# A change to a kernel

A Trainium2 kernel in Tile. Each change is traced through the code before it is run; then its result is given, and at the end why.

## The inputs

From the reference program:

~~~python
D_MODEL = 1024
BATCH = 1
SEQ = 256
DEPTH = 2
GRID_W = 64
CTX_LEN = 256
ATTN_HEAD_DIM = 64
ATTN_HEADS = 8
ATTN_KV_HEADS = 2
ATTN_Q_PER_KV = ATTN_HEADS // ATTN_KV_HEADS
ATTN_WIDTH = ATTN_HEADS * ATTN_HEAD_DIM
ATTN_KV_WIDTH = ATTN_KV_HEADS * ATTN_HEAD_DIM
Q_BLOCK = 128
ROPE_THETA = 10000.0
ROPE_AXIS_DIM = ATTN_HEAD_DIM // 2
GLA_HEADS = 4
GLA_DK = 64
GLA_DV = 128
GLA_K_WIDTH = GLA_HEADS * GLA_DK
GLA_V_WIDTH = GLA_HEADS * GLA_DV
GLA_GATE_RANK = 16
GLA_GATE_TEMP = 16.0
GLA_CHUNK = 64
SGU_GROUPS = 4
SGU_CHUNK = 128
SGU_WIDTH = 512
SGU_GROUP_DIM = SGU_WIDTH // SGU_GROUPS
DEEPNORM_ALPHA = (2 * DEPTH) ** 0.25
DEEPNORM_BETA = (8 * DEPTH) ** -0.25
EPS = 1e-6
SPLIT_SIZES = (
    ATTN_WIDTH, ATTN_KV_WIDTH, ATTN_KV_WIDTH, ATTN_WIDTH,
    GLA_K_WIDTH, GLA_K_WIDTH, GLA_V_WIDTH, GLA_GATE_RANK, GLA_GATE_RANK,
    GLA_V_WIDTH,
    SGU_WIDTH, SGU_WIDTH, SGU_WIDTH,
    D_MODEL, D_MODEL, D_MODEL,
)
PROJ_WIDTH = sum(SPLIT_SIZES)
DN_HEADS = 4
def setup_inputs(seed=0):
    out = dict(first_inputs(seed))
    for name, value in second_inputs(seed + 1).items():
        if name != "x":
            out[name + "_2"] = value
    return out
def setup_inputs(seed=0):
    import zlib
    import numpy as np
    out = dict(_drawn_inputs(seed))
    spreads = {}
    factors = {'ctx': 8.0,
     'c_ctx': 8.0,
     'b_ada': 8.0,
     'attn_q_norm': 8.0,
     'attn_k_norm': 8.0,
     'gla_a2_f': 8.0,
     'gla_ab_f': 8.0,
     'gla_a2_b': 8.0,
     'gla_ab_b': 8.0,
     'gla_o_norm': 64.0,
     'sgu_ln_g': 22.149,
     'sgu_ln_b': 45.73,
     'sgu_b': 42.216,
     'w_br_attn': 7.467,
     'cf_conv_b_2': 5.345,
     'cf_ln_w_2': 3.674,
     'cf_ln_b_2': 8.0,
     'gate_b_2': 8.0,
     'dn_norm_w_2': 3.077}
    for name, (base, spread) in spreads.items():
        noise = np.random.default_rng([zlib.crc32(name.encode()), seed]).standard_normal(out[name].shape)
        drawn = base * np.exp(spread * noise) if base else spread * noise
        out[name] = __import__('jax').numpy.asarray(drawn.astype(out[name].dtype))
    for name, factor in factors.items():
        out[name] = (out[name] * factor).astype(out[name].dtype)
    return out
~~~

## The kernel

This version passes the check below. Parts that the changes do not touch are left out, as marked.

~~~python
import numpy as np
import concourse.bass as bass
import concourse.tile as tile
from concourse import mybir
F32 = mybir.dt.float32
F32R = mybir.dt.float32r
I32 = mybir.dt.int32
U8 = mybir.dt.uint8
AF = mybir.ActivationFunctionType
ALU = mybir.AluOpType
AX = mybir.AxisListType
PSUM = bass.MemoryType.PSUM
P = 128
D = 1024
KT = 8
EPS = 1e-6
ALPHA = float(4.0 ** 0.25)
A_Q, A_K, A_V, A_G = 0, 512, 640, 768
G_Q, G_K, G_V, G_A, G_G = 1280, 1536, 1792, 2304, 2336
S_U, S_V, S_G = 2848, 3360, 3872
M_A, M_G, M_S = 4384, 5408, 6432
Q2, K2, V2, Z_A, AB2, CF_V, CF_G, Z_B, GT2 = 0, 512, 1024, 1536, 2048, 2064, 2576, 3088, 3600
def plan():
# ... lines 24 to 27 left out
    for l in range(2):
        def att():
            for c0 in (A_K, A_Q, A_Q + 256):
                for kk in range(2):
                    keys.append(("mv", "w1", l, c0, kk))
        def sgu():
            for g in range(2):
                for kk in range(2):
                    keys.append(("mv", "w1", l, S_V + 256 * g, kk))
            for c0 in (S_U, S_G):
                for c in range(4):
                    keys.append(("st", "w1", l, c0 + 128 * c))
        def gla(g):
            keys.append(("st", "w1", l, G_K + 128 * g))
            for kk in range(2):
                keys.append(("mv", "w1", l, G_V + 256 * g, kk))
            keys.append(("st", "w1", l, G_Q + 128 * g))
        def gate(c0):
            for c in range(4):
                keys.append(("st", "w1", l, c0 + 128 * c))
        def branch(name, m0):
            for jj in range(4):
                keys.append(("br", name, l, jj))
                keys.append(("st", "w1", l, m0 + 256 * jj))
                keys.append(("st", "w1", l, m0 + 256 * jj + 128))
        att()
        sgu()
        gla(0)
        branch("bs", M_S)
        gate(A_G)
        gla(1)
        branch("ba", M_A)
        gate(G_G)
        branch("bg", M_G)
        for n in ((4, 5) if l == 0 else ()):
            for kp in range(4):
                keys.append(("ada", 0, n, kp))
        for n in (range(6) if l == 0 else ()):
            for kp in range(4):
                keys.append(("ada", 1, n, kp))
        for g in range(4):
            for kk in range(2):
                keys.append(("mv", "wo", l, 256 * g, kk))
    for l in range(2):
        for base in (K2, V2, Q2, CF_V, CF_G, Z_A, Z_B):
            for c in range(4):
                keys.append(("st", "w2", l, base + 128 * c))
        for c in range(16):
            keys.append(("st", "w2", l, GT2 + 128 * c))
        for jj in range(4):
            keys.append(("br", "dn", l, jj))
            keys.append(("br", "cf", l, jj))
        for g in range(4):
            for kk in range(2):
                keys.append(("mv", "wo2", l, 256 * g, kk))
    return keys
PLAN = plan()
INDEX = {k: i for i, k in enumerate(PLAN)}
def piece(key, mats):
    if key[0] == "ada":
        _, l, n, kp = key
        w = mats["ada"][l][kp * 256:(kp + 1) * 256, n * 512:(n + 1) * 512]
        return w.reshape(2, P, 512).transpose(1, 0, 2).reshape(P, 1024)
    if key[0] == "st":
        _, name, l, c0 = key
        return mats[name][l][:, c0:c0 + P].reshape(8, P, P).transpose(1, 0, 2).reshape(P, 1024)
    if key[0] == "mv":
        _, name, l, c0, kk = key
        w = mats[name][l][kk * 512:(kk + 1) * 512, c0:c0 + 256]
        return w.reshape(4, P, 256).transpose(1, 0, 2).reshape(P, 1024)
    _, name, l, jj = key
    w = mats[name][l][:, jj * 256:(jj + 1) * 256]
    return w.reshape(4, P, 2, P).transpose(1, 2, 0, 3).reshape(P, 1024)
COLS = {}
def _cols():
    at = 0
    def put(name, n):
        nonlocal at
        COLS[name] = (at, n)
        at += n
    for l in range(2):
        put(("onorm", l), 1)
        put(("sgug", l), 4)
        put(("sgub", l), 4)
        put(("nw", l), 8)
        put(("qkvw", l), 60)
        put(("dnw", l), 1)
        put(("cfw", l), 124)
        put(("cfb", l), 4)
        put(("cflw", l), 4)
        put(("cflb", l), 4)
        put(("gb", l), 16)
        put(("dt", l), 8)
        put(("al", l), 8)
    put("c", 16)
    return at
NCOL = _cols()
class Builder:
    def __init__(self, nc, tc, io):
        self.nc, self.tc, self.io = nc, tc, io
        self.n = 0
    def nm(self, s):
        self.n += 1
        return f"{s}_{self.n}"
    def t(self, pool, shape, dt=F32, tag=None, bufs=None):
        kw = {"tag": tag}
        if bufs is not None:
            kw["bufs"] = bufs
        return pool.tile(shape, dt, name=self.nm(tag), **kw)
    def big(self, shape, dt=F32):
        return self.bigp.tile(shape, dt, name=self.nm("big"), tag="big")
    def ps(self, shape=(P, 512)):
        return self.psX.tile(list(shape), F32, name=self.nm("px"), tag="px")
    def psg(self, shape=(P, 512)):
        return self.psG.tile(list(shape), F32, name=self.nm("pg"), tag="pg")
    def split(self, h, l, src):
        self.nc.scalar.copy(h, src)
        self.nc.vector.tensor_tensor(l, src, h.bitcast(F32), ALU.subtract)
    def mm(self, out, lhsT, rhs, start, stop):
        self.nc.tensor.matmul(out, lhsT, rhs, start=start, stop=stop)
    def mm3(self, out, lh, ll, rh, rl, start, stop):
        self.mm(out, lh, rh, start, False)
        self.mm(out, lh, rl, False, False)
        self.mm(out, ll, rh, False, stop)
    def tr(self, out, in_):
        k = in_.shape[0]
        self.nc.tensor.transpose(out, in_, self.ident[:k, :k])
    def urgent(self):
        return self.tc.high_priority(offset=3000)
    def weight(self, key, split=True):
        nc = self.nc
        with self.urgent():
            raw = self.t(self.wpool, [P, 1024], tag="raw", bufs=3)
            nc.sync.dma_start(raw, self.io["W"][INDEX[key]])
            h = self.t(self.wpool, [P, 1024], F32R, tag="wh")
            l = self.t(self.wpool, [P, 1024], F32R, tag="wl")
            self.split(h, l, raw)
        return h, l
    def rstd(self, pool, out, x, n):
        nc = self.nc
        sh = self.t(pool, [P, n], I32, tag="nw_s")
        nc.vector.tensor_scalar(sh, x.bitcast(I32), 1, None, ALU.logical_shift_right)
        yi = self.t(pool, [P, n], I32, tag="nw_i")
        nc.vector.tensor_scalar(yi, sh, -1.0, float(0x5f3759df), ALU.mult, ALU.add)
        xh = self.t(pool, [P, n], tag="nw_x")
        nc.vector.tensor_scalar(xh, x, -0.5, None, ALU.mult)
        y = yi.bitcast(F32)
        for it in range(3):
            a = self.t(pool, [P, n], tag="nw_a")
            nc.vector.tensor_tensor(a, y, y, ALU.mult)
            b = self.t(pool, [P, n], tag="nw_b")
            nc.vector.tensor_tensor(b, a, xh, ALU.mult)
            o = out if it == 2 else self.t(pool, [P, n], tag="nw_y")
            nc.vector.scalar_tensor_tensor(o, b, 1.5, y, ALU.add, ALU.mult)
            y = o
    def col(self, name):
        a, n = COLS[name]
        return self.cols[:, a:a + n]
    def gemm_st(self, key, t0, tn, width=P):
        h, l = self.weight(key)
        ps = self.psg()
        out = ps[:, :tn]
        for k in range(KT):
            self.mm3(out, h[:, k * P:(k + 1) * P], l[:, k * P:(k + 1) * P],
                     self.hTh[:, k, t0:t0 + tn], self.hTl[:, k, t0:t0 + tn], k == 0, k == KT - 1)
        return out
    def gemm_mv(self, keys, actT, tiles, evac):
        w = [self.weight(k) for k in keys]
        ah, al = actT
        for i in tiles:
            ps = self.psg()
            out = ps[:, :256]
            for k in range(KT):
                h, l = w[k // 4]
                rh = h[:, (k % 4) * 256:(k % 4 + 1) * 256]
                rl = l[:, (k % 4) * 256:(k % 4 + 1) * 256]
                sh = ah[:, k, i * P:(i + 1) * P]
                sl = al[:, k, i * P:(i + 1) * P]
                self.mm(out, sh, rh, k == 0, False)
                self.mm(out, sl, rh, False, False)
                self.mm(out, sh, rl, False, k == KT - 1)
            with self.urgent():
                evac(i, out)
    def build(self):
        nc, tc, io = self.nc, self.tc, self.io
        with tc.tile_pool(name="const", bufs=1) as cp, \
                tc.tile_pool(name="w", bufs=4) as wpool, \
                tc.tile_pool(name="small", bufs=4) as small, \
                tc.tile_pool(name="psG", bufs=2, space=PSUM) as psG, \
                tc.tile_pool(name="psX", bufs=6, space=PSUM) as psX:
            self.cp, self.wpool, self.small, self.psG, self.psX = cp, wpool, small, psG, psX
            con = cp.tile([P, 6 * P], F32, name="con")
            nc.scalar.dma_start(con, io["con"])
            self.ident, self.U1, self.L1, self.Us, self.Ls, self.ones = (con[:, i * P:(i + 1) * P] for i in range(6))
            self.mask = cp.tile([P, 7, P], U8, name="mask")
            self.cols = cp.tile([P, NCOL], F32, name="cols")
            nc.scalar.dma_start(self.cols, io["cols"])
            self.rope = cp.tile([P, 2, 2, 64], F32, name="rope")
            nc.scalar.dma_start(self.rope, io["rope"])
            self.eps = cp.tile([P, 1], F32, name="eps")
            nc.vector.memset(self.eps, EPS)
            self.one = cp.tile([P, 1], F32, name="one")
            nc.vector.memset(self.one, 1.0)
            self.inv512 = cp.tile([P, P], F32, name="inv512")
            nc.vector.memset(self.inv512, 1.0 / 512.0)
            self.sel = cp.tile([P, 4], F32, name="sel")
            nc.vector.memset(self.sel, 0.0)
            nc.vector.memset(self.sel[:, 0:1], 1.0)
            nc.vector.memset(self.sel[:, 3:4], 1.0)
            cc = self.col("c")
            sg = cp.tile([P, 16], F32, name="csg")
            nc.scalar.activation(sg, cc, AF.Sigmoid)
            self.sc = cp.tile([P, 8, 2], F32, name="sc")
            nc.vector.tensor_tensor(self.sc.rearrange("p a b -> p (a b)"), cc, sg, ALU.mult)
            with tc.tile_pool(name="act", bufs=1) as self.act, tc.tile_pool(name="big", bufs=7) as self.bigp:
                self.first_block()
            with tc.tile_pool(name="act2", bufs=1, reuse_waits="tile") as self.act:
                self.second_block()
            self.xp.release()
    def first_block(self):
        self.hTh = self.t(self.act, [P, KT, 512], F32R, tag="hTh")
        self.hTl = self.t(self.act, [P, KT, 512], F32R, tag="hTl")
        with self.tc.tile_pool(name="start", bufs=1) as sp:
            self.start(sp)
        self.trunk(0)
        self.xp = self.tc.alloc_tile_pool(name="x2", bufs=1, side="right")
        self.x2 = [self.t(self.xp, [P, D], tag=f"x2{i}") for i in range(2)]
        self.trunk(1)
        self.res = self.x2
    def start(self, sp):
        nc, io = self.nc, self.io
        mask = self.t(sp, [P, 7, P], tag="mask")
        nc.gpsimd.dma_start(mask, io["mask"])
        nc.gpsimd.tensor_copy(self.mask, mask)
        xT = self.t(sp, [P, KT, 512], tag="xT")
        nc.scalar.dma_start(xT, io["xT"])
        bada = self.t(sp, [2, 2048], tag="bada")
        nc.scalar.dma_start(bada, io["bada2"])
        sch = self.t(sp, [P, 8, 2], F32R, tag="sch")
        scl = self.t(sp, [P, 8, 2], F32R, tag="scl")
        self.split(sch, scl, self.sc)
        mod = self.t(sp, [P, 16, 2], tag="mod")
        row = self.t(sp, [2, 2048], tag="row")
        for half in range(2):
            pt = self.ps()
            for part in range(2):
                n = 2 * part + half
                ps = self.ps()
                for kp in range(4):
                    wh, wl = self.weight(("ada", 0, n, kp))
                    for k2 in range(2):
                        k = kp * 2 + k2
                        sl = slice(k2 * 512, (k2 + 1) * 512)
                        self.mm3(ps[0:2, :], sch[:, k, :], scl[:, k, :], wh[:, sl], wl[:, sl], k == 0, k == 7)
                r = row[:, n * 512:(n + 1) * 512]
                nc.vector.scalar_tensor_tensor(r, ps[0:2, :], float(part), bada[:, n * 512:(n + 1) * 512], ALU.add, ALU.add)
                for c in range(4):
                    j = part * 4 + c
                    self.tr(pt[:, 2 * j:2 * j + 2], r[:, c * P:(c + 1) * P])
                nc.vector.tensor_copy(mod[:, part * 8 + half * 4:part * 8 + half * 4 + 4, :],
                                      pt[:, part * 8:part * 8 + 8].rearrange("p (a b) -> p a b", b=2))
            for k in range(4 * half, 4 * half + 4):
                v = xT[:, k, 0:256]
                nc.vector.tensor_scalar(v, v, mod[:, 8 + k, 1:2], mod[:, k, 1:2], ALU.mult, ALU.add)
                v = xT[:, k, 256:512]
                nc.scalar.activation(v, v, AF.Identity, bias=mod[:, k, 0:1], scale=mod[:, 8 + k, 0:1])
                self.split(self.hTh[:, k, :], self.hTl[:, k, :], xT[:, k, :])
    def trunk(self, l):
        nc, tc, io = self.nc, self.tc, self.io
        self.T0, self.TN = (0, 512) if l == 0 else (256, 256)
        self.tiles = [0, 1, 2, 3] if l == 0 else [2, 3]
        TN = self.TN
        with tc.tile_pool(name=f"m{l}", bufs=1) as mp:
            self.mp = mp
            self.yraw_a = self.big([P, 4, TN])
            self.yraw_g = self.big([P, 4, TN])
            if l == 0:
                self.m = [self.big([P, 4, TN]) for _ in range(2)]
            else:
                m = self.big([P, 8, TN])
                self.m = [m[:, 0:4], m[:, 4:8]]
            self.decay_inputs(l)
            with tc.tile_pool(name=f"sgu{l}", bufs=1) as sp:
                self.attention(l)
                self.sgu(l, sp)
            self.gla(l, 0)
            self.branch(l, "bs", M_S, 0)
            self.gate_y(l, A_G, self.yraw_a)
            if l == 0:
                with tc.tile_pool(name="ada", bufs=1, reuse_waits="tile") as dp:
                    self.gla(l, 1)
                    self.adaln(dp)
            else:
                self.gla(l, 1)
            self.branch(l, "ba", M_A, 1)
            self.gate_y(l, G_G, self.yraw_g)
            with tc.tile_pool(name=f"late{l}", bufs=1, reuse_waits="tile") as lp:
                self.lp = lp
                self.mh = self.t(lp, [P, 8, TN], F32R, tag="mh")
                self.ml = self.t(lp, [P, 8, TN], F32R, tag="ml")
                self.branch(l, "bg", M_G, 2)
                self.out_ln(l)
    def sgu(self, l, sp):
        nc, tc, io = self.nc, self.tc, self.io
        T0, TN = self.T0, self.TN
        nt = len(self.tiles)
        wsT = self.t(sp, [P, 4, P], tag="wsT")
        nc.gpsimd.dma_start(wsT, io["sguw"][l])
        bs = self.t(sp, [P, 4, P], tag="bs")
        nc.gpsimd.dma_start(bs, io["sgub"][l])
        sv = self.big([P, nt, 512])
        for g in range(2):
            def evac(i, ps, g=g):
                nc.scalar.copy(sv[:, self.tiles.index(i), g * 256:(g + 1) * 256], ps)
            self.gemm_mv([("mv", "w1", l, S_V + 256 * g, kk) for kk in range(2)], (self.hTh, self.hTl), self.tiles, evac)
        mv = self.t(sp, [P, nt, 2], tag="mv")
        for i in range(nt):
            st = self.t(self.small, [P, 6], tag="st")
            nc.vector.bn_stats(st, sv[:, i, :])
            nc.vector.bn_aggr(mv[:, i, :], st)
        ve = self.t(sp, [P, nt], tag="ve")
        nc.vector.tensor_scalar(ve, mv[:, :, 1], EPS, None, ALU.add)
        rs = self.t(sp, [P, nt], tag="rs")
        self.rstd(self.small, rs, ve, nt)
        for i in range(nt):
            nc.vector.tensor_scalar(sv[:, i, :], sv[:, i, :], mv[:, i, 0:1], rs[:, i:i + 1], ALU.subtract, ALU.mult)
        su = self.big([P, 4, TN])
        for c in range(4):
            ps = self.gemm_st(("st", "w1", l, S_U + P * c), T0, TN)
            with self.urgent():
                nc.scalar.copy(su[:, c, :], ps)
        pr = self.ps()
        self.mm(pr, self.ones, wsT.rearrange("p a b -> p (a b)"), True, True)
        gcol, bcol = self.col(("sgug", l)), self.col(("sgub", l))
        for g in range(4):
            base = bs[:, g, :]
            nc.vector.scalar_tensor_tensor(base, pr[:, g * P:(g + 1) * P], bcol[:, g:g + 1], base, ALU.mult, ALU.add)
        for g in range(4):
            pm = self.ps()
            for i in range(nt):
                self.mm(pm[:, i * P:(i + 1) * P], sv[:, i, g * P:(g + 1) * P], wsT[:, g, :], True, True)
            mix = self.t(sp, [P, nt, P], tag="mix")
            nc.vector.scalar_tensor_tensor(mix, pm[:, :TN].rearrange("p (a b) -> p a b", b=P), gcol[:, g:g + 1],
                                           bs[:, g:g + 1, :].to_broadcast([P, nt, P]), ALU.mult, ALU.add)
            nc.vector.tensor_tensor(su[:, g, :], su[:, g, :], mix.rearrange("p a b -> p (a b)"), ALU.mult)
        self.gate_y(l, S_G, su)
    def gate_y(self, l, c0, y):
        nc = self.nc
        self.yh = self.big([P, 4, self.TN], F32R)
        self.yl = self.big([P, 4, self.TN], F32R)
        for c in range(4):
            ps = self.gemm_st(("st", "w1", l, c0 + P * c), self.T0, self.TN)
            sl = self.t(self.mp, [P, self.TN], tag="th", bufs=3)
            with self.urgent():
                nc.scalar.activation(sl, ps, AF.Silu)
            nc.vector.tensor_tensor(sl, sl, y[:, c, :], ALU.mult)
            self.split(self.yh[:, c, :], self.yl[:, c, :], sl)
    def branch(self, l, name, m0, which):
        nc = self.nc
        TN = self.TN
        for jj in range(4):
            wh, wl = self.weight(("br", name, l, jj))
            for j2 in range(2):
                j = jj * 2 + j2
                pg = self.gemm_st(("st", "w1", l, m0 + P * j), self.T0, TN)
                th = self.t(self.mp, [P, TN], tag="th", bufs=3)
                with self.urgent():
                    nc.scalar.activation(th, pg, AF.Tanh, scale=0.5)
                pb = self.psg()[:, :TN]
                for k in range(4):
                    o = (j2 * 4 + k) * P
                    self.mm3(pb, wh[:, o:o + P], wl[:, o:o + P], self.yh[:, k, :], self.yl[:, k, :], k == 0, k == 3)
                m_ = self.m[j // 4][:, j % 4, :]
                with self.urgent():
                    if which == 0:
                        nc.vector.scalar_tensor_tensor(m_, th, 1.0, pb, ALU.add, ALU.mult)
                    else:
                        nc.vector.scalar_tensor_tensor(th, th, 1.0, pb, ALU.add, ALU.mult)
# ... lines 406 to 408 left out
    def attention(self, l):
        nc, tc, io = self.nc, self.tc, self.io
        T0, TN = self.T0, self.TN
        with tc.tile_pool(name=f"att{l}", bufs=1, reuse_waits="tile") as ap:
            wr = self.t(ap, [P, 2, 64], tag="wr")
# ... lines 414 to 434 left out
            def evac(i, ps):
                nc.scalar.copy(kv[i], ps)
            self.gemm_mv([("mv", "w1", l, A_K, kk) for kk in range(2)], (self.hTh, self.hTl), range(4), evac)
            for g in range(2):
                def evac(i, ps, g=g):
                    nc.scalar.copy(qkv[i][:, g * 256:(g + 1) * 256], ps)
# ... lines 441 to 491 left out
            for i in self.tiles:
                nk = 256 if i < 2 else 512
                for pr in range(4):
# ... lines 495 to 531 left out
                    for a in range(2):
                        nc.scalar.copy(self.yraw_a[64 * a:64 * a + 64, pr, tt:tt + P], pv[:, a * P:(a + 1) * P])
    def decay_inputs(self, l):
        nc, io = self.nc, self.io
        halves = self.halves = [(0, 512)] if l == 0 else [(0, 256), (256, 256)]
        self.paT = self.t(self.mp, [33, 512], tag="paT")
        nc.vector.memset(self.paT[32:33, :], 1.0)
        raw = self.t(self.wpool, [P, 256], tag="raw", bufs=3)
        nc.gpsimd.dma_start(raw, io["wga"][l])
        wah = self.t(self.wpool, [P, 256], F32R, tag="wh")
        wal = self.t(self.wpool, [P, 256], F32R, tag="wl")
        self.split(wah, wal, raw)
        for (a, n) in halves:
            pa = self.psg()[:, :n]
            for k in range(KT):
                self.mm3(pa[0:32], wah[:, k * 32:(k + 1) * 32], wal[:, k * 32:(k + 1) * 32],
                         self.hTh[:, k, a:a + n], self.hTl[:, k, a:a + n], k == 0, k == KT - 1)
            with self.urgent():
                nc.scalar.copy(self.paT[0:32, a:a + n], pa[0:32])
    def gla(self, l, hp):
        nc, tc, io = self.nc, self.tc, self.io
        T0, TN = self.T0, self.TN
        nt = len(self.tiles)
        with tc.tile_pool(name=f"gla{l}{hp}", bufs=1, reuse_waits="tile") as gp:
# ... lines 556 to 569 left out
            def evac(i, ps):
                nc.scalar.copy(v[:, i, :], ps)
            self.gemm_mv([("mv", "w1", l, G_V + 256 * hp, kk) for kk in range(2)], (self.hTh, self.hTl), range(4), evac)
            q = self.t(gp, [P, 2, TN], tag="q")
            ps = self.gemm_st(("st", "w1", l, G_Q + P * hp), T0, TN)
            with self.urgent():
                for hh in range(2):
# ... lines 577 to 603 left out
            S = self.t(gp, [P, 4, 2, P], tag="S")
# ... lines 605 to 610 left out
            up = self.t(gp, [P, 4, 2, P], tag="ab")
            for i2 in range(2):
                w_ = self.t(gp, [P, 2, 256], tag="kdec")
                for h in range(2):
                    for i in range(2):
                        nc.scalar.activation(w_[:, h, i * P:(i + 1) * P], c4[:, h, 2 * i2 + i, :], AF.Exp,
                                             bias=cl[:, h, 2 * i2 + i:2 * i2 + i + 1], scale=-1.0)
                nc.vector.tensor_tensor(w_, w_, kd[:, :, i2 * 256:(i2 + 1) * 256], ALU.mult)
                pt = self.ps()
                for i in range(2):
                    for h in range(2):
                        o = (i * 2 + h) * P
                        self.tr(pt[:, o:o + P], w_[:, h, i * P:(i + 1) * P])
                kt = self.t(gp, [P, 512], tag="kt")
                nc.scalar.copy(kt, pt)
                pu = self.ps()
                for i in range(2):
                    for h in range(2):
                        o = (i * 2 + h) * P
                        self.mm(pu[:, o:o + P], kt[:, o:o + P], v[:, 2 * i2 + i, h * P:(h + 1) * P], True, True)
                nc.scalar.copy(up[:, 2 * i2:2 * i2 + 2].rearrange("p a b c -> p (a b c)"), pu)
            for (rows, order) in ((slice(0, 64), (0, 1, 2, 3)), (slice(64, 128), (1, 0, 3, 2))):
                nc.gpsimd.memset(S[rows, order[0]], 0.0)
                nc.scalar.copy(S[rows, order[1]], up[rows, order[0]])
                for n in (1, 2):
                    i, nx = order[n], order[n + 1]
                    for h in range(2):
                        nc.vector.scalar_tensor_tensor(S[rows, nx, h, :], S[rows, i, h, :], de[rows, h, i:i + 1],
                                                       up[rows, i, h, :], ALU.mult, ALU.add)
            onorm = self.col(("onorm", l))
            oraw = self.t(gp, [P, nt, 2, P], tag="ab")
            ss = self.t(gp, [P, nt, 2], tag="ss")
            for n, i in enumerate(self.tiles):
                tt = i * P - T0
                cv = c[:, :, i * P:(i + 1) * P]
                qv = q[:, :, tt:tt + P]
                kv = kd[:, :, i * P:(i + 1) * P]
                att = self.t(gp, [P, 2, P], tag="att", bufs=2)
                p0 = self.ps()
                for a in range(2):
                    self.mm(p0[:, a * P:(a + 1) * P], kd[:, a, i * P:(i + 1) * P], q[:, a, tt:tt + P], True, True)
                nc.vector.tensor_tensor(att, p0[:, :256].rearrange("p (a b) -> p a b", a=2),
                                        self.ident[:, None, :].to_broadcast([P, 2, P]), ALU.mult)
                for levs in (range(0, 4), range(4, 7)):
                    nl = len(levs)
                    e = self.t(gp, [P, nl, 2, P], tag="e", bufs=2)
                    for li, lev in enumerate(levs):
                        B = 1 << lev
                        src = cv.rearrange("p h (n b) -> p h n b", b=2 * B)
                        dst = e[:, li].rearrange("p h (n b) -> p h n b", b=2 * B)
                        nc.vector.tensor_tensor(dst, src, src[:, :, :, B - 1:B].to_broadcast([P, 2, P // (2 * B), 2 * B]), ALU.subtract)
                    ef = e.rearrange("p l h t -> p (l h t)")
                    nc.scalar.activation(ef, ef, AF.Abs)
                    nc.scalar.activation(ef, ef, AF.Exp, scale=-1.0)
                    qe = self.t(gp, [P, nl, 2, P], tag="qe")
                    nc.vector.tensor_tensor(qe, e, qv[:, None].to_broadcast([P, nl, 2, P]), ALU.mult)
                    for li, lev in enumerate(levs):
                        B = 1 << lev
                        w = qe[:, li].rearrange("p h (n b) -> p (h n) b", b=2 * B)
                        nc.gpsimd.memset(w[0:64, :, 0:B], 0.0)
                        nc.gpsimd.memset(w[64:128, :, B:2 * B], 0.0)
                    nc.vector.tensor_tensor(e, e, kv[:, None].to_broadcast([P, nl, 2, P]), ALU.mult)
                    for li, lev in enumerate(levs):
                        pa = self.ps()
                        for a in range(2):
                            self.mm(pa[:, a * P:(a + 1) * P], e[:, li, a, :], qe[:, li, a, :], True, True)
                        nc.vector.copy_predicated(att, self.mask[:, lev, None, :].to_broadcast([P, 2, P]),
                                                  pa[:, :256].rearrange("p (a b) -> p a b", a=2))
                ec = self.t(gp, [P, 2, P], tag="ec")
                nc.scalar.activation(ec, cv, AF.Exp)
                nc.vector.tensor_tensor(ec, ec, qv, ALU.mult)
                po = self.ps()
                for h in range(2):
                    o = po[:, h * P:(h + 1) * P]
                    self.mm(o, att[:, h, :], v[:, i, h * P:(h + 1) * P], True, False)
                    self.mm(o, ec[:, h, :], S[:, i, h, :], False, True)
                nc.scalar.copy(oraw[:, n].rearrange("p a b -> p (a b)"), po[:, :256])
                sq = self.t(gp, [P, 2, P], tag="sq")
                nc.scalar.activation(sq.rearrange("p a b -> p (a b)"), po[:, :256], AF.Square)
                nc.vector.tensor_reduce(ss[:, n], sq, AX.X, ALU.add)
            ssf = ss.rearrange("p a b -> p (a b)")
            nc.vector.tensor_scalar(ssf, ssf, 1.0 / 128.0, EPS, ALU.mult, ALU.add)
            rs = self.t(gp, [P, 2 * nt], tag="rs")
            self.rstd(self.small, rs, ssf, 2 * nt)
            of = oraw.rearrange("p n h t -> p (n h) t")
            nc.vector.tensor_tensor(of, of, rs[:, :, None].to_broadcast([P, 2 * nt, P]), ALU.mult)
            for n2 in range(nt // 2):
                pt = self.ps()
                for h in range(2):
                    for n in range(2):
                        self.tr(pt[:, (h * 2 + n) * P:(h * 2 + n + 1) * P], oraw[:, 2 * n2 + n, h, :])
                nc.scalar.activation(self.yraw_g[:, 2 * hp:2 * hp + 2, n2 * 256:(n2 + 1) * 256],
                                     pt.rearrange("p (a b) -> p a b", a=2), AF.Copy, scale=onorm)
    def adaln(self, lp):
        nc, tc, io = self.nc, self.tc, self.io
        self.g0 = self.big([P, 2, D])
        self.g1 = self.big([P, D])
        self.mod1 = self.t(self.cp, [P, 16, 2], tag="mod1")
        for (l, n) in [(0, 4), (0, 5)] + [(1, n) for n in range(6)]:
            vs = (0,) if l == 1 and n >= 4 else (0, 1)
            bp = self.t(lp, [P, 512], tag="bp")
            nc.gpsimd.memset(bp, 0.0)
            nc.gpsimd.dma_start(bp[0:1, :], io["bada"][l:l + 1, n * 512:(n + 1) * 512])
            acc = {v: self.t(lp, [P, 512], tag=f"acc{v}") for v in vs}
            for kp in range(4):
                raw = self.t(self.wpool, [P, 1024], tag="raw", bufs=3)
                nc.sync.dma_start(raw, io["W"][INDEX[("ada", l, n, kp)]])
                for k2 in range(2):
                    k = 2 * kp + k2
                    for v in vs:
                        nc.vector.scalar_tensor_tensor(acc[v], raw[:, k2 * 512:(k2 + 1) * 512], self.sc[:, k, v:v + 1],
                                                       bp if k == 0 else acc[v], ALU.mult, ALU.add)
            off = (n % 2) * 512
            if n >= 4:
                for v in vs:
                    ps = self.ps()
                    self.mm(ps, self.ones, acc[v], True, True)
                    dst = (self.g0[:, v] if l == 0 else self.g1)[:, off:off + 512]
                    nc.scalar.activation(dst, ps, AF.Copy, scale=0.5)
            else:
                ps = self.ps()
                for v in vs:
                    self.mm(ps[0:2, :], self.sel[:, 2 * v:2 * v + 2], acc[v], v == 0, v == 1)
                row = self.t(lp, [2, 512], tag="arow")
                nc.scalar.activation(row, ps[0:2, :], AF.Copy, bias=float(n // 2))
                pt = self.ps()
                for c in range(4):
                    self.tr(pt[:, 2 * c:2 * c + 2], row[:, c * P:(c + 1) * P])
                nc.scalar.copy(self.mod1[:, 4 * n:4 * n + 4, :], pt[:, 0:8].rearrange("p (a b) -> p a b", b=2))
    def out_ln(self, l):
        nc, tc, io = self.nc, self.tc, self.io
        lp = self.lp
        T0, TN = self.T0, self.TN
        pgb = self.big([P, 2, D])
        nc.gpsimd.dma_start(pgb[:, 0], io["postg"][l])
        nc.gpsimd.dma_start(pgb[:, 1], io["postb"][l])
        if l == 0:
            rx = [self.big([P, 2, D]) for _ in range(2)]
            r = {i: rx[i // 2][:, i % 2] for i in range(4)}
            for i in range(4):
                nc.gpsimd.dma_start(r[i], io["xtok"][i])
            self.res = [r[2], r[3]]
        else:
            r = {2: self.res[0], 3: self.res[1]}
        st = {i: self.t(lp, [P, 4, 6], tag=f"st{i}") for i in self.tiles}
        gate = [self.g0[:, 1], self.g0[:, 0]] if l == 0 else [None, self.g1]
        for g in range(4):
            def evac(i, ps, g=g):
                i = i + T0 // P
                sl = slice(g * 256, (g + 1) * 256)
                t_ = self.t(lp, [P, 256], tag="ot", bufs=2)
                nc.vector.tensor_tensor(t_, ps, gate[i // 2][:, sl], ALU.mult)
                nc.vector.scalar_tensor_tensor(r[i][:, sl], r[i][:, sl], ALPHA, t_, ALU.mult, ALU.add)
                nc.vector.bn_stats(st[i][:, g, :], r[i][:, sl])
            self.gemm_mv([("mv", "wo", l, 256 * g, kk) for kk in range(2)], (self.mh, self.ml), range(len(self.tiles)), evac)
        for i in self.tiles:
            mv = self.t(self.small, [P, 2], tag="mv")
            nc.vector.bn_aggr(mv, st[i])
            ve = self.t(self.small, [P, 1], tag="ve")
            nc.vector.tensor_scalar(ve, mv[:, 1:2], EPS, None, ALU.add)
            rs = self.t(self.small, [P, 1], tag="rs")
            self.rstd(self.small, rs, ve, 1)
            nc.vector.tensor_scalar(r[i], r[i], mv[:, 0:1], rs, ALU.subtract, ALU.mult)
            nc.vector.tensor_tensor(r[i], r[i], pgb[:, 0], ALU.mult)
            nc.vector.tensor_tensor(r[i] if l == 0 else self.x2[i - 2], r[i], pgb[:, 1], ALU.add)
            if l == 0:
                v = 1 if i < 2 else 0
                for b in range(2):
                    pt = self.ps()
                    for c in range(4):
                        self.tr(pt[:, c * P:(c + 1) * P], r[i][:, (b * 4 + c) * P:(b * 4 + c + 1) * P])
                    h = self.t(lp, [P, 4, P], tag="h", bufs=2)
                    for c in range(4):
                        k = b * 4 + c
                        if b:
                            nc.vector.tensor_scalar(h[:, c], pt[:, c * P:(c + 1) * P], self.mod1[:, 8 + k, v:v + 1], self.mod1[:, k, v:v + 1], ALU.mult, ALU.add)
                        else:
                            nc.scalar.activation(h[:, c], pt[:, c * P:(c + 1) * P], AF.Identity,
                                                 bias=self.mod1[:, k, v:v + 1], scale=self.mod1[:, 8 + k, v:v + 1])
                    self.split(self.hTh[:, b * 4:b * 4 + 4, i * P:(i + 1) * P], self.hTl[:, b * 4:b * 4 + 4, i * P:(i + 1) * P], h)
    def second_block(self):
        nc, tc, io = self.nc, self.tc, self.io
        for l in range(2):
            self.hybrid(l)
        with tc.tile_pool(name="fin", bufs=1) as fp:
            fw = self.t(fp, [P, D], tag="fw")
            nc.gpsimd.dma_start(fw, io["finw"])
            for i in range(2):
                rs = self.rms_col(fp, self.res[i])
                o = self.t(fp, [P, D], tag="o", bufs=2)
                nc.vector.scalar_tensor_tensor(o, self.res[i], rs, fw, ALU.mult, ALU.mult)
                nc.sync.dma_start(io["out"][i], o)
    def rms_col(self, pool, x):
        nc = self.nc
        sq = self.t(pool, [P, D], mybir.dt.bfloat16, tag="rsq")
        ss = self.t(self.small, [P, 1], tag="rss")
        nc.scalar.activation(sq, x, AF.Square, accum_out=ss)
        nc.vector.tensor_scalar(ss, ss, 1.0 / D, EPS, ALU.mult, ALU.add)
        rs = self.t(self.small, [P, 1], tag="rrs")
        self.rstd(self.small, rs, ss, 1)
        return rs
    def hybrid(self, l):
        nc, tc, io = self.nc, self.tc, self.io
        self.T0, self.TN = 0, 256
        T = 256
        self.hTh = self.t(self.act, [P, KT, T], F32R, tag="hTh")
        self.hTl = self.t(self.act, [P, KT, T], F32R, tag="hTl")
        with tc.tile_pool(name=f"hy{l}", bufs=1) as hp:
            nw = self.col(("nw", l))
            for i in range(2):
                rs = self.rms_col(hp, self.res[i])
                xs = self.t(hp, [P, D], tag="xs")
                nc.vector.tensor_scalar(xs, self.res[i], rs, None, ALU.mult)
                for b in range(2):
                    pt = self.ps()
                    for c in range(4):
                        self.tr(pt[:, c * P:(c + 1) * P], xs[:, (b * 4 + c) * P:(b * 4 + c + 1) * P])
                    for c in range(4):
                        k = b * 4 + c
                        h = self.hTh[:, k, i * P:(i + 1) * P]
                        nc.scalar.activation(h, pt[:, c * P:(c + 1) * P], AF.Copy, scale=nw[:, k:k + 1])
                        nc.vector.scalar_tensor_tensor(self.hTl[:, k, i * P:(i + 1) * P], pt[:, c * P:(c + 1) * P], nw[:, k:k + 1],
                                                       h.bitcast(F32), ALU.mult, ALU.subtract)
            yah = self.t(hp, [P, 4, T], F32R, tag="yah")
            yal = self.t(hp, [P, 4, T], F32R, tag="yal")
            ybh = self.t(hp, [P, 4, T], F32R, tag="ybh")
            ybl = self.t(hp, [P, 4, T], F32R, tag="ybl")
            za = self.t(hp, [P, 4, T], tag="za")
            tg = self.t(hp, [P, 8, 2, T], tag="tg")
            hb = self.t(hp, [P, 16], tag="hb")
            nc.vector.tensor_scalar(hb, self.col(("gb", l)), 0.5, None, ALU.mult)
            with tc.tile_pool(name=f"cf{l}", bufs=1, reuse_waits="tile") as fp:
                with tc.tile_pool(name=f"dn{l}", bufs=1, reuse_waits="tile") as dp:
                    self.delta(l, dp, za, yah, yal)
# ... lines 845 to 849 left out
            mp = self.tc.alloc_tile_pool(name=f"mo{l}", bufs=1, reuse_waits="tile")
# ... lines 851 to 867 left out
                def evac(i, ps, g=g):
                    x = self.res[i][:, g * 256:(g + 1) * 256]
                    nc.vector.scalar_tensor_tensor(x, ps, 0.5, x, ALU.mult, ALU.add)
                self.gemm_mv([("mv", "wo2", l, 256 * g, kk) for kk in range(2)], (mh, ml), range(2), evac)
            mp.release()
    def conv(self, out, src, w, taps, n):
        nc = self.nc
        nc.vector.tensor_scalar(out, src[:, 0:n], w[:, 0:1], None, ALU.mult)
        for i in range(1, taps):
            nc.vector.scalar_tensor_tensor(out, src[:, i:i + n], w[:, i:i + 1], out, ALU.mult, ALU.add)
    def delta(self, l, dp, za, yah, yal):
        nc, tc, io = self.nc, self.tc, self.io
        T = 256
# ... lines 881 to 895 left out
        a_, b_ = ab[:, :, 0:8], ab[:, :, 8:16]
        nc.vector.tensor_tensor(a_, a_, self.col(("dt", l))[:, None, :].to_broadcast([P, 2, 8]), ALU.add)
        e1 = self.t(dp, [P, 2, 8], tag="e1")
        nc.scalar.activation(e1, a_, AF.Abs)
# ... lines 900 to 954 left out
        for dr in range(2):
# ... lines 956 to 961 left out
            for n, i in enumerate(order):
# ... lines 963 to 986 left out
                W = self.t(dp, [P, 4, P], tag="W", bufs=2)
# ... lines 988 to 991 left out
                for h in range(4):
                    self.tr(pu[:, h * P:(h + 1) * P], eA[:, h, :])
                m0 = self.mask[:, 0, None, :].to_broadcast([P, 4, P])
                nc.vector.copy_predicated(W, m0, pu.rearrange("p (a b) -> p a b", a=4))
                nc.vector.copy_predicated(Tm, m0, eA)
                for lev in range(1, 7):
                    pu = self.ps()
                    for h in range(4):
                        self.mm(pu[:, h * P:(h + 1) * P], eA[:, h, :], W[:, h, :], True, True)
                    U = self.t(dp, [P, 4, P], tag="U")
# ... lines 1002 to 1076 left out
    def conformer(self, l, fp, ybh, ybl):
        nc, tc, io = self.nc, self.tc, self.io
        T = 256
# ... lines 1080 to 1119 left out
def lay_out(inp):
# ... lines 1121 to 1123 left out
    W = np.empty((len(PLAN), P, 1024), np.float32)
# ... lines 1125 to 1133 left out
    def put(name, v):
        at, n = COLS[name]
        cols[:, at:at + n] = v
    for l in range(2):
# ... lines 1138 to 1147 left out
        put(("gb", l), f["gate_b_2"][l].reshape(16, P).T)
        put(("dt", l), f["dt_bias_2"][l].reshape(1, 8))
        put(("al", l), f["a_log_2"][l].reshape(1, 8))
    put("c", np.stack([f["c"][0].reshape(8, P), f["c_ctx"].reshape(8, P)], axis=-1).transpose(1, 0, 2).reshape(P, 16))
# ... lines 1152 to 1182 left out
    a["rope"] = np.ascontiguousarray(rope.astype(np.float32))
    return a
def kernel(**inputs):
    import concourse.bacc as bacc
    from concourse.bass_utils import run_bass_kernel_spmd
    arrays = lay_out(inputs)
    nc = bacc.Bacc("TRN2", target_bir_lowering=False, num_devices=1)
    io = {}
    for name, v in arrays.items():
        io[name] = nc.dram_tensor(f"in_{name}", v.shape, mybir.dt.from_np(v.dtype), kind="ExternalInput").ap()
    out = nc.dram_tensor("out_y", (256, D), F32, kind="ExternalOutput").ap()
    io["out"] = out.rearrange("(i p) d -> i p d", p=P)
    with tile.TileContext(nc) as tc:
        Builder(nc, tc, io).build()
    r = run_bass_kernel_spmd(nc, [{f"in_{k}": v for k, v in arrays.items()}], core_ids=[0])
    return r.results[0]["out_y"].reshape(1, 256, D)
~~~

## The check

Each version is built for the chip and then run in the instruction-level simulator with its race detector on. The run must end, and the outputs must be finite and agree with the reference within bounds. A version can fail by a data race, a semaphore race, a deadlock, NaN or inf, wrong values, a read of memory that it has not written, or a refusal by the build. The simulator fills memory that was never written with NaN and refuses most reads of bytes that still belong to an earlier tile. Tile gives a tile its slot at its first write; tiles of one tag take their slots in the order in which the code first writes them, while other ready work may be reordered; a deadlock over slots is found when the kernel is built.

## Change 1, to the kernel above

~~~diff
--- before.py
+++ after.py
@@ -134,7 +134,9 @@
         if bufs is not None:
             kw["bufs"] = bufs
         return pool.tile(shape, dt, name=self.nm(tag), **kw)
-    def big(self, shape, dt=F32):
+    def big(self, shape, dt=F32, tag=None):
+        if tag:
+            return self.bigp.tile(shape, dt, name=self.nm(tag), tag=tag, bufs=1)
         return self.bigp.tile(shape, dt, name=self.nm("big"), tag="big")
     def ps(self, shape=(P, 512)):
         return self.psX.tile(list(shape), F32, name=self.nm("px"), tag="px")
@@ -239,7 +241,7 @@
             nc.scalar.activation(sg, cc, AF.Sigmoid)
             self.sc = cp.tile([P, 8, 2], F32, name="sc")
             nc.vector.tensor_tensor(self.sc.rearrange("p a b -> p (a b)"), cc, sg, ALU.mult)
-            with tc.tile_pool(name="act", bufs=1) as self.act, tc.tile_pool(name="big", bufs=7) as self.bigp:
+            with tc.tile_pool(name="act", bufs=1) as self.act, tc.tile_pool(name="big", bufs=3) as self.bigp:
                 self.first_block()
             with tc.tile_pool(name="act2", bufs=1, reuse_waits="tile") as self.act:
                 self.second_block()
@@ -299,13 +301,15 @@
         TN = self.TN
         with tc.tile_pool(name=f"m{l}", bufs=1) as mp:
             self.mp = mp
-            self.yraw_a = self.big([P, 4, TN])
-            self.yraw_g = self.big([P, 4, TN])
             if l == 0:
-                self.m = [self.big([P, 4, TN]) for _ in range(2)]
+                self.yraw_a = self.big([P, 4, TN], tag="ya")
+                self.yraw_g = self.big([P, 4, TN], tag="yg")
+                self.m = [self.big([P, 4, TN], tag=f"m{i}") for i in range(2)]
             else:
-                m = self.big([P, 8, TN])
+                m = self.big([P, 8, TN], tag="m0")
                 self.m = [m[:, 0:4], m[:, 4:8]]
+                y = self.big([P, 8, TN], tag="m1")
+                self.yraw_a, self.yraw_g = y[:, 0:4], y[:, 4:8]
             self.decay_inputs(l)
             with tc.tile_pool(name=f"sgu{l}", bufs=1) as sp:
                 self.attention(l)
@@ -704,7 +708,7 @@
     def adaln(self, lp):
         nc, tc, io = self.nc, self.tc, self.io
         self.g0 = self.big([P, 2, D])
-        self.g1 = self.big([P, D])
+        self.g1 = self.big([P, D], tag="ya")
         self.mod1 = self.t(self.cp, [P, 16, 2], tag="mod1")
         for (l, n) in [(0, 4), (0, 5)] + [(1, n) for n in range(6)]:
             vs = (0,) if l == 1 and n >= 4 else (0, 1)
@@ -745,7 +749,7 @@
         nc.gpsimd.dma_start(pgb[:, 0], io["postg"][l])
         nc.gpsimd.dma_start(pgb[:, 1], io["postb"][l])
         if l == 0:
-            rx = [self.big([P, 2, D]) for _ in range(2)]
+            rx = [self.big([P, 2, D], tag=t) for t in ("m0", "yg")]
             r = {i: rx[i // 2][:, i % 2] for i in range(4)}
             for i in range(4):
                 nc.gpsimd.dma_start(r[i], io["xtok"][i])
~~~

### Trace

1. The diff by hunk.
- `big` gains `tag`. A tagged call makes a tile of that tag in `bigp` with `bufs=1`; an untagged call still uses tag "big".
- The pool "big" goes from `bufs=7` to `bufs=3`.
- `trunk`, l=0: `yraw_a` in tag "ya", `yraw_g` in "yg", `m` in "m0" and "m1", each [P,4,512].
- `trunk`, l=1: `m` is [P,8,256] in "m0"; one [P,8,256] tile in "m1" is cut into `yraw_a` = `y[:, 0:4]` and `yraw_g` = `y[:, 4:8]`.
- `adaln`: `g1` [P,1024] moves to "ya". `g0` stays in "big".
- `out_ln`, l=0: `rx[0]` goes to "m0", `rx[1]` to "yg". `pgb` stays in "big".

2. Space. The largest tile of each tag takes 4*512*4 = 8192 bytes per partition: [P,4,512], [P,8,256] and [P,2,D] all give 8192, and `g1` takes 4096 inside an 8192 slot. Old total: 7*8192 = 57344. New total: 3*8192 + 4*8192 = 57344. There is no growth, so neighbouring pools are unaffected.

3. Tag "ya". Writers: attention of l=0 by `nc.scalar.copy(self.yraw_a[64 * a:64 * a + 64, pr, tt:tt + P], ...)`, then `adaln` by `nc.scalar.activation(dst, ps, AF.Copy, scale=0.5)` for (1,4) and (1,5). Is `yraw_a` still needed when `g1` is first written? Its last printed reader is `self.gate_y(l, A_G, self.yraw_a)`, which stands before `adaln(dp)`. `g1` then waits for that tile's release. `g1` is read in l=1 by `gate[i // 2][:, sl]` with i = 2, 3, index 1. Does l=1 put another tile in "ya"? No: its `yraw_a` is in "m1". That choice lets `g1` stay in "ya" until l=1's `out_ln` with no later tile waiting for its slot.

4. Tag "yg". `yraw_g` is written by `gla(0,0)` and `gla(0,1)` and last read by `gate_y(l, G_G, self.yraw_g)`. `rx[1]` is first written by `nc.gpsimd.dma_start(r[i], io["xtok"][i])` for i=2 in `out_ln(0)`, later in the code. It holds r[2], r[3], so `self.res = [r[2], r[3]]` lives here through all of trunk 1. Trunk 1 allocates nothing in "yg". The read in `out_ln(1)`, `r = {2: self.res[0], 3: self.res[1]}`, finds the data intact.

5. Tag "m0". In l=0 `m[0]` is written by branch "bs" through `scalar_tensor_tensor(m_, ...)`, and its use ends with branch "bg", whose final accumulation is partly left out but belongs to branch. `rx[0]` follows in `out_ln(0)`; it carries tiles 0 and 1 of the residual. Its last reads are the transposes `self.tr(pt[...], r[i][...])` for i = 0, 1. The l=1 `m` is first written in branch "bs" of trunk 1, after them in code. `rx[0]` is not in `self.res`, so no later reader exists.

6. Tag "m1". l=0's `m[1]` ends with branch "bg". In l=1 the joint tile is first written by attention. Do the two views overlap? Elements 0..1023 of the free axis go to `yraw_a` and 1024..2047 to `yraw_g`. With TN=256, attention writes `tt` = 0 and 128 for i = 2, 3; `gla` writes `[:, 2 * hp:2 * hp + 2, 0:256]` with nt//2 = 1. Both stay inside [P,4,256]. The slices take the same form as `m[:, 0:4]`, and `gate_y` reads `y[:, c, :]` for c up to 3. Each pair of rows of `yraw_g` has its writer: hp=0 rows 0,1 and hp=1 rows 2,3, before `gate_y(G_G)`.

7. Tag "big", three slots, l=0, taken in order of first write. In `sgu`: `sv` takes one, `su` a second. `gate_y(S_G)` needs `yh` and `yl` while `su` is read as `y`. `sv` is dead after the `pm` matmuls, so the set is `su`, `yh`, `yl`: exactly three. Branch "bs" reads `yh`, `yl`. `gate_y(A_G)` makes a new pair: one free slot (from `su`) and one after branch "bs" has ended. The first write `self.split(self.yh[:, c, :], ...)` waits only on earlier code.

8. `adaln` adds `g0` while the A_G pair is still to be read by branch "ba": `yh`, `yl`, `g0` are three. `gate_y(G_G)` then needs two slots with `g0` live. Both come from the old pair, dead after branch "ba". `pgb` in `out_ln(0)` needs a slot while `g0` is live, and the G_G pair dies with branch "bg". The peak is three everywhere in the printed lines.

9. Can the tighter count close a cycle? The second G_G tile waits for branch "ba"; branch "ba" needs `psg` banks (2), `wh`/`wl` (4 each) and `th` (3). All these tags are claimed in code order, so `gate_y(G_G)` cannot take a `psg` or `th` slot ahead of a branch tile that has not yet taken its own. A `gate_y` bank held before the slot is free is released by `nc.scalar.activation(sl, ps, AF.Silu)` into `th`, which needs no "big" slot. Every wait therefore points backwards in the code. The DMA loads of `pgb` and `rx` likewise wait on earlier work only.

10. Tag "big", l=1. `g0` and `pgb` of l=0 end in `out_ln(0)`. Then `sv`, `su`, `yh`, `yl` follow the same pattern, without `g0`; `pgb` of l=1 finds a slot after branch "bg" at the latest. There is no `rx`. `self.res` becomes `x2`, in its own pool, so nothing of `bigp` is used after it closes.

11. Left-out lines: parts of attention (414-434, 441-491, 495-531), gla (556-569, 577-603, 605-610) and branch (406-408) are not printed. An untagged `self.big` call there would add to the count of three; that cannot be settled from the print. The printed SBUF tiles made in attention and gla come from `ap`, `gp` or `small` where their allocation is visible.

12. Ordering between engines. Reused slots are guarded by tile releases that depend on all accessors, including the reads by TensorE and the gpsimd DMA into "m0" and "yg". The Trainium skill says of DMA that only the full completion semaphore shows landed data; those waits are generated for `r[i]` reads as for any tile. No new engine touches a new memory: all are SBUF tiles with the same engines as before, and no PSUM bank changes.

13. Weighing. No printed line gives a clobbered tile, an overlap, a missing writer or a cycle. The riskiest new access is `g1` in "ya" beside l=1's `yraw_a`; it closes on `y = self.big([P, 8, TN], tag="m1")`. The tightest count is `yh`, `yl`, `g0` on three slots, closed by branch "ba" standing before `gate_y(G_G)`. The remaining doubt is an unseen `self.big` call. The forecast is a pass.

Verdict before the run: it passes the check (chance of passing: 88 in 100).

### Result

The version passed the check.

## Why change 1 passed

A near version deadlocked:

~~~text
DeadlockException: Deadlock detected!
Tile big_932_4815 (needed by I-4851, InstTensorTensor from kernel.py::147) is waiting for a slot of tag 'big' of pool 'big' (bufs=3); all of that tag's slots are held by big_796_4126, big_797_4127, big_931_4814.
Tile th_952_4955 (needed by I-4956, InstActivation from kernel.py::384) is waiting for a slot of tag 'th' of pool 'm0' (bufs=3); all of that tag's slots are held by th_937_4847, th_942_4883, th_947_4919.
Tile pg_963_5004 (needed by I-5005, InstMatmult from kernel.py::149) is waiting for a slot of tag 'pg' of pool 'psG' (bufs=2); all of that tag's slots are held by pg_951_4930, pg_961_4977.
[cut]
~~~

From that version to this one:

~~~diff
--- before.py
+++ after.py
@@ -302,11 +302,13 @@
         with tc.tile_pool(name=f"m{l}", bufs=1) as mp:
             self.mp = mp
-            self.yraw_a = self.big([P, 4, TN], tag="ya")
-            self.yraw_g = self.big([P, 4, TN], tag="yg")
             if l == 0:
+                self.yraw_a = self.big([P, 4, TN], tag="ya")
+                self.yraw_g = self.big([P, 4, TN], tag="yg")
                 self.m = [self.big([P, 4, TN], tag=f"m{i}") for i in range(2)]
             else:
                 m = self.big([P, 8, TN], tag="m0")
                 self.m = [m[:, 0:4], m[:, 4:8]]
+                y = self.big([P, 8, TN], tag="m1")
+                self.yraw_a, self.yraw_g = y[:, 0:4], y[:, 4:8]
             self.decay_inputs(l)
             with tc.tile_pool(name=f"sgu{l}", bufs=1) as sp:
@@ -707,5 +709,5 @@
         nc, tc, io = self.nc, self.tc, self.io
         self.g0 = self.big([P, 2, D])
-        self.g1 = self.big([P, D])
+        self.g1 = self.big([P, D], tag="ya")
         self.mod1 = self.t(self.cp, [P, 16, 2], tag="mod1")
         for (l, n) in [(0, 4), (0, 5)] + [(1, n) for n in range(6)]:
@@ -748,5 +750,5 @@
         nc.gpsimd.dma_start(pgb[:, 1], io["postb"][l])
         if l == 0:
-            rx = [self.big([P, 2, D]) for _ in range(2)]
+            rx = [self.big([P, 2, D], tag=t) for t in ("m0", "yg")]
             r = {i: rx[i // 2][:, i % 2] for i in range(4)}
             for i in range(4):
~~~

The tightest place is tag "big" with `bufs=3` after `adaln`. `g0` stays live until `gate = [self.g0[:, 1], self.g0[:, 0]]` is read in `out_ln(0)`. Beside it, `gate_y(l, G_G, self.yraw_g)` needs `self.yh` and `self.yl`, which makes exactly three. The line that keeps the count is `self.g1 = self.big([P, D], tag="ya")`.

The near version had `self.g1 = self.big([P, D])`. Its message shows the three slots held by big_796 and big_797, likely `g0` and `g1`, and by big_931, likely `yh`. big_932, likely `yl`, is needed by the subtraction in `split` and waits for a slot. That makes four live tiles on three slots. `g0` and `g1` are released only after `out_ln`, which needs this `yl` through branch "bg".

The move to "ya" is safe because `yraw_a` of l=0 is last read before `adaln`, and because l=1 puts both raw outputs in "m1". Had `yraw_a` of l=1 stayed in "ya", it would have waited for `g1`, whose last reader is `out_ln(1)` (not run).

`rx` in "m0" and "yg" leaves `g0` and `pgb` in "big" at `out_ln(0)`. Untagged, `g0`, `pgb` and two `rx` tiles would be four even without `g1` (not run). The rule, that a tile waits while all slots of its tag are held, comes from the message.

On a chip. No chip run of this version is shown, and a pass in the simulator leaves that open.

The trace in hindsight. The forecast was right. Steps 7 and 8 decided it, counting `yh`, `yl` and `g0` on three slots; step 3 showed why `g1` can stay in "ya" through l=1.

Step 9 is false where it says a bank "is released by `nc.scalar.activation(sl, ps, AF.Silu)` into `th`, which needs no "big" slot". `th` has `bufs=3` and each `th` tile of `gate_y` is held until `split` has read it. The near message shows three held and the fourth, th_952, waiting behind the "big" slot. Here that wait still ends, because the old pair is released after branch "ba", which is earlier code.

The doubt in step 11 about an unseen untagged `self.big` call is settled as far as it matters: the build found no deadlock.

To carry over. When a shared tag is cut to fewer slots, count the long-lived tiles together with the pair written beside them, and check that each tile moved to another tag has no later tile there that must be written before its last read.
